# A change to a kernel

A Trainium2 kernel in raw Bass. Each change is traced through the code before it is run; then its result is given, and at the end why.

## The inputs

From the reference program:

~~~python
D_MODEL = 2048
BATCH = 1
SEQ = 1024
DEPTH = 2
CHUNK = 64
D_MIX = D_MODEL
POOL_WINDOWS = (2, 4, 8, 16)
A_WIDTH = D_MIX // 4
A_GROUP = A_WIDTH // len(POOL_WINDOWS)
B_WIDTH = D_MIX // 2
B_HEAD_DIM = 64
B_HEADS = B_WIDTH // B_HEAD_DIM
B_KV_HEADS = 2
B_WINDOW = 128
B_WINDOW_CHUNKS = B_WINDOW // CHUNK
ROPE_THETA = 500000.0
ROPE_DIM = B_HEAD_DIM // 4
C_WIDTH = D_MIX - A_WIDTH - B_WIDTH
C_HEAD_DIM = 64
C_HEADS = C_WIDTH // C_HEAD_DIM
C_LEFT_CHUNKS = 8
C_BAND_CHUNKS = C_LEFT_CHUNKS + 1
C_MAX_REL = 128
SPLIT_SIZES = (A_WIDTH, A_WIDTH,
               B_WIDTH, B_KV_HEADS * B_HEAD_DIM, B_KV_HEADS * B_HEAD_DIM, B_WIDTH,
               C_WIDTH, C_WIDTH, C_WIDTH, C_WIDTH)
D_IN = sum(SPLIT_SIZES)
VALUE_SLOTS = (0, 4, 8)
DEEPNORM_ALPHA = (2.0 * DEPTH) ** 0.25
DEEPNORM_BETA = (8.0 * DEPTH) ** -0.25
LN_EPS = 1e-5
NEG_INF = -1e30
kernel_name = "hybrid_pool_swa_chunkrel_deepnorm"
_drawn_inputs = setup_inputs
def setup_inputs(seed: int = 0) -> dict:
    key = jax.random.key(seed)
    ks = jax.random.split(key, 9)
    x = jax.random.normal(ks[0], (BATCH, SEQ, D_MODEL), jnp.float32)
    col_scale = []
    for i, s in enumerate(SPLIT_SIZES):
        col_scale.append(np.full((s,), DEEPNORM_BETA if i in VALUE_SLOTS else 1.0, np.float32))
    col_scale = jnp.asarray(np.concatenate(col_scale))
    w_in = jax.random.normal(ks[1], (DEPTH, D_MODEL, D_IN), jnp.float32) * (D_MODEL ** -0.5) * col_scale
    a_group_w = jax.random.normal(ks[2], (DEPTH, len(POOL_WINDOWS), A_GROUP, A_GROUP), jnp.float32) * (A_GROUP ** -0.5)
    a_scale = 1.0 + 0.1 * jax.random.normal(ks[3], (DEPTH, A_WIDTH), jnp.float32)
    b_sinks = 0.5 * jax.random.normal(ks[4], (DEPTH, B_HEADS), jnp.float32)
    c_rel_bias = 0.5 * jax.random.normal(ks[5], (DEPTH, C_HEADS, 2 * C_MAX_REL + 1), jnp.float32)
    w_out = jax.random.normal(ks[6], (DEPTH, D_MIX, D_MODEL), jnp.float32) * (D_MIX ** -0.5) * DEEPNORM_BETA
    ln_gain = 1.0 + 0.05 * jax.random.normal(ks[7], (DEPTH, D_MODEL), jnp.float32)
    ln_bias = 0.02 * jax.random.normal(ks[8], (DEPTH, D_MODEL), jnp.float32)
    return {"x": x, "w_in": w_in, "a_group_w": a_group_w, "a_scale": a_scale,
            "b_sinks": b_sinks, "c_rel_bias": c_rel_bias, "w_out": w_out,
            "ln_gain": ln_gain, "ln_bias": ln_bias}
def setup_inputs(seed=0):
    import zlib
    import numpy as np
    out = dict(_drawn_inputs(seed))
    spreads = {}
    factors = {'a_scale': 8.0, 'b_sinks': 8.0, 'c_rel_bias': 8.0}
    for name, (base, spread) in spreads.items():
        noise = np.random.default_rng([zlib.crc32(name.encode()), seed]).standard_normal(out[name].shape)
        drawn = base * np.exp(spread * noise) if base else spread * noise
        out[name] = __import__('jax').numpy.asarray(drawn.astype(out[name].dtype))
    for name, factor in factors.items():
        out[name] = (out[name] * factor).astype(out[name].dtype)
    return out
~~~

## The kernel

This version passes the check below. Parts that the changes do not touch are left out, as marked.

~~~python
from contextlib import ExitStack
import numpy as np
import concourse.bass as bass
from concourse import mybir
F32 = mybir.dt.float32
F32R = mybir.dt.float32r
ALU = mybir.AluOpType
ACT = mybir.ActivationFunctionType
AX = mybir.AxisListType.X
ds = bass.ds
P = 128
D = 2048
SEQ = 1024
DEPTH = 2
HALF = 512
STEPS = DEPTH * (SEQ // HALF)
KT = D // P
HD = 64
A_WIDTH = D // 4
A_GROUPS = 4
WINDOWS = (2, 4, 8, 16)
B_WIDTH = D // 2
B_HEADS = B_WIDTH // HD
B_TILES = B_HEADS // 2
C_WIDTH = D - A_WIDTH - B_WIDTH
C_PAIRS = C_WIDTH // P
CHUNK = 64
CHUNKS = HALF // CHUNK
TWOS = B_TILES // 2
C_KEYS = 640
NEAR = 256
MAX_REL = 128
ROPE_DIM = HD // 4
ROPE_THETA = 500000.0
SCALE = float(HD) ** -0.5
ALPHA = (2.0 * DEPTH) ** 0.25
LN_EPS = 1e-5
NEG_INF = -1e30
QT = HALF // P
UNIT = 512
RING = 4
FIRST = 7
AHEAD = 3
U_C = 24
U_KV = 8
U_B = 8
U_N = 16
# ... lines 48 to 50 left out
U_STEP = O0 + 4 * U_N
MIX_A, MIX_B, MIX_C = 0, A_GROUPS, A_GROUPS + B_TILES
MIX_ORDER = list(range(MIX_B)) + list(range(MIX_C, KT)) + list(range(MIX_B, MIX_C))
MIXES = 2 * C_PAIRS + B_TILES
ROTS = 1 + B_TILES
QS = C_PAIRS + ROTS
TZ = 384
X_AT = (1, 3, 5, 7, 9, 11, 13, 14)
X_LOAD = (6, 6, 9, 11, 13, 15, 17, 19)
LN_V = 1408
SWAP = [i + 8 if i < 8 else i - 8 if i < 16 else i for i in range(32)]
def build(nc, x, x_t, wall, a_gw, a_scale, sinks, rel_rev, ln_gain, ln_bias, rope_cos, rope_sin,
          pool_coef, pool_inv, out):
    with ExitStack() as ctx:
        def sb(name, shape, dt=F32):
            return ctx.enter_context(nc.sbuf_tensor(name, shape, dt))
        def next_address():
            return -(-nc.sbuf_base // 32) * 32
        def psum(name, shape):
            return ctx.enter_context(nc.psum_tensor(name, shape, F32))
        def sem(name):
            return ctx.enter_context(nc.semaphore(name))
        x1 = nc.dram_tensor("x1_scratch", (SEQ, D), F32, kind="Internal").ap()
        res_d = nc.dram_tensor("res_scratch", (4, P, QT, 512), F32, kind="Internal").ap()
        hist_d = nc.dram_tensor("hist_scratch", (C_PAIRS, P, 5, 512), F32, kind="Internal").ap()
        rel_d = nc.dram_tensor("bias_row_scratch", (DEPTH * 8, TZ), F32, kind="Internal").ap()
        tz_d = nc.dram_tensor("bias_rows_scratch", (DEPTH * 8, P * TZ), F32, kind="Internal").ap()
# ... lines 78 to 85 left out
        bk_at = next_address()
# ... lines 87 to 91 left out
        pt = sb("pt", [P, 5, 2, 2, P], F32R)
        pth, ptl = (pt[:, :, :, n, :] for n in range(2))
        prob = sb("prob", [P, 2, C_KEYS])
        res_at = next_address()
        res = sb("res", [P, QT, 512])
        gates = [sb("gate0", [P, HALF]), sb("gate1", [P, HALF])]
        gate = gates[0]
        tmp = sb("tmp", [P, HALF])
        av = sb("av", [P, 16 + HALF])
        s0 = sb("s0", [P, 16 + HALF])
        s1 = sb("s1", [P, 16 + HALF])
        brope = sb("brope", [P, 2, 512])
        ident = sb("ident", [P, P])
# ... lines 105 to 110 left out
        scale1 = sb("scale1", [P, 1])
# ... lines 112 to 126 left out
        cv = [m[:, MIX_B + 2:MIX_B + 4, :].rearrange("p a (b n) -> p (a b) n", n=P) for m in (mixh, mixl)]
        cq = [m[:, MIX_B + 6, :] for m in (mixh, mixl)]
        ya_h, ya_l = (m[:, MIX_B + 7, :] for m in (mixh, mixl))
        gw = nc.alloc_sbuf_tensor_at("gw", [P, P], F32, offset=bq_at)
        gwh, gwl = (bq0[:, 4 + 2 * n:5 + 2 * n, :, :].rearrange("p c h q -> p (c h q)") for n in range(2))
        c_att = nc.alloc_sbuf_tensor_at("c_att", [P, HALF], F32, offset=bk_at)
        c_low = nc.alloc_sbuf_tensor_at("c_low", [HD, HALF], F32, offset=bk_at + 4 * (HD + HALF))
        bq = [bq0[:, :, :, :], mixl[:, MIX_B + 6:MIX_B + 8, :].rearrange("p a n -> p (a n)")
              .rearrange("p (c h q) -> p c h q", c=CHUNKS, h=2)]
        att = nc.alloc_sbuf_tensor_at("att", [P, 2, HALF], F32, offset=x_at + 4 * HALF * (2 * KT + MIX_B + 6))
        bv = nc.alloc_sbuf_tensor_at("bv", [P, CHUNKS, 2, P], F32R, offset=res_at)
        stats = av[:, 0:QT * 4 * 6].rearrange("p (t c s) -> p t c s", t=QT, c=4)
        ROWS = [slice(HD * h, HD * (h + 1)) for h in range(2)]
# ... lines 140 to 143 left out
        acc = [psum("acc0", [P, 512]), psum("acc1", [P, 512])]
        sc = [psum("sc0", [P, 1024]), psum("sc1", [P, 1024])]
        pv = psum("pv", [P, 1024])
        c_out = [pv[:, 512 * t:512 * (t + 1)] for t in range(2)]
# ... lines 148 to 164 left out
        a_full = sem("a_full")
# ... lines 166 to 202 left out
        c_low_ok = sem("c_low_ok")
        c_fold = sem("c_fold")
# ... lines 205 to 214 left out
        tanh_ok = sem("tanh_ok")
        gate_ok = sem("gate_ok")
        prod_ok = sem("prod_ok")
        mixh_ok = sem("mixh_ok")
        mixl_ok = sem("mixl_ok")
# ... lines 220 to 241 left out
        def layer(it):
            return it // 2
        def half(it):
            return it % 2
        def x_rows(it):
            src = x if layer(it) == 0 else x1
            return src[half(it) * HALF:(half(it) + 1) * HALF, :]
        def transposed(it, n):
            return n + (16 * (it - 2) + 2)
        def x_taken(it, n):
            return (xl_ok, n + 16 * (it + 1)) if layer(it + 1) == 0 else (tr_full, transposed(it + 1, n))
        def last_rows(t, a, b):
            return sums[:, 4 * t:4 * t + 4, :].rearrange("p c n -> p (c n)")[:, a:b]
        def c_seen(it, j):
            return (0, 512 - C_KEYS // 2) if half(it) else (512 - P * j, 0)
        def unit(it, r):
            return r + it * U_STEP
        def probs(v):
            return last_prob if isinstance(v, int) and v == B_TILES - 1 else b_prob
# ... lines 261 to 264 left out
            def wait_alone(semaphore, value):
                sp.wait_ge(semaphore, value)
                sp.sem_inc(sp_step, 1)
            def load_unit(it, r, slot, at=None):
                sp.wait_ge(w_lo, unit(it, r) + 1)
                sp.dma_start(raw[:, slot, :], wall[layer(it), ds(r if at is None else at, 1)].rearrange("o p n -> (o p) n")
                             ).then_inc(w_raw[slot], 16)
            def load_ln(it, n):
                sp.wait_ge(res_out, 64 * (it + 1) + 16)
                sp.dma_start(res[:], res_d[ds(n, 1)].rearrange("o p t n -> (o p) t n")).then_inc(ln_in, 16)
                for slot, v in enumerate((ln_gain, ln_bias)):
                    sp.dma_start(prob[:, slot, 0:512], v[layer(it), ds(n, 1), :].to_broadcast([P, 512])
                                 ).then_inc(ln_in, 16)
            def store_ln(it, n):
                wait_alone(ln_ok, n + (4 * it + 1))
                dst = (x1 if layer(it) == 0 else out)[half(it) * HALF:(half(it) + 1) * HALF, :]
                sp.dma_start(dst.rearrange("(t p) (c n) -> c p t n", p=P, n=512)[ds(n, 1)]
                             .rearrange("o p t n -> (o p) t n"), res[:]).then_inc(ln_out, 16)
                wait_alone(ln_out, n * 16 + (64 * it + 16))
# ... lines 284 to 396 left out
        def _(pe):
            def mm(o, lhsT, rhs, start, stop):
                return nc.tensor.matmul(o, lhsT, rhs, start=start, stop=stop)
# ... lines 400 to 414 left out
            def transpose_x(g, bank):
                for b in range(4):
                    last = nc.tensor.transpose(bank[:, b * P:(b + 1) * P], prob[:, g % 2, b * P:(b + 1) * P], ident[:])
                last.then_inc(tr_full, 1)
            def transpose_values(bank):
                for b in range(QT):
                    last = nc.tensor.transpose(bank[:, b * P:(b + 1) * P], tmp[:, b * P:(b + 1) * P], ident[:])
                last.then_inc(vn_full, 1)
            def b_transpose_values():
                for c in range(CHUNKS):
                    last = nc.tensor.transpose(sc[1][:, P * c:P * (c + 1)], v_cols[:, CHUNK * c:CHUNK * c + P], ident[:])
                last.then_inc(vn_full, 1)
# ... lines 427 to 439 left out
            def c_transpose(it, p, j):
                c0 = 0 if half(it) else 512 - P * j
                for h in range(2):
                    pe.wait_ge(cs_prob, p * 8 + (8 * C_PAIRS * it + 2 * j + h + 1))
                    for b in range(c0 // P, 5):
                        cs = slice(b * P, (b + 1) * P)
                        last = nc.tensor.transpose(sc[h][:, cs], prob[:, h, cs], ident[:])
                    last.then_inc(ct_full, 1)
            def c_attend(it, p, j):
                pe.wait_ge(c_fold, p * 4 + (4 * C_PAIRS * it + j + 1))
                pe.wait_ge(ct_lo, p * 8 + (8 * C_PAIRS * it + 2 * j + 2 + 2))
                v0 = 0 if half(it) else 4 - j
                for h in range(2):
                    for v in range(v0, 5):
                        last = mm(c_out[j % 2][:, 2 * P * h:2 * P * (h + 1)], cv[h][:, j + v, :],
                                  pt[:, v, h, :, :].rearrange("p l q -> p (l q)"), v == v0, v == 4)
                last.then_inc(c_pv, 1)
# ... lines 457 to 469 left out
            def b_transpose(it, v, g):
                for u in range(2):
                    pe.wait_ge(bs_prob, v * 2 + (2 * B_TILES * it + u + 1))
                    for c in range(4):
                        last = nc.tensor.transpose(b_sc[g][:, u, c, :], probs(v)[:, u, c, :], ident[:])
                    last.then_inc(bt_full, 1)
            def b_attend(it, v, g):
                pe.wait_ge(prod_ok, MIXES * it + 2 * C_PAIRS + 2)
                pe.wait_ge(b_fold, v + (B_TILES * it + 1))
                for u in range(2):
                    pe.wait_ge(bt_lo, v * 2 + (2 * B_TILES * it + u + 1 + 4))
                    for c in range(4):
                        n = 4 * u + c
                        o = pv[:, P * n:P * (n + 1)]
                        mm(o, bv[:, n, g, :], b_pth[:, u, c, :], True, False)
                        last = mm(o, bv[:, n, g, :], b_ptl[:, u, c, :], False, True)
                last.then_inc(b_pv, 1)
            pe.wait_ge(ident_ok, 2)
            for it in range(STEPS):
# ... lines 489 to 495 left out
                    def quarter(s, bank, **how):
                        project(it, p * U_C + s, s % 4, acc[bank][:, :], s % RING, **how)
# ... lines 498 to 552 left out
                def second(s):
                    project(it, B0 + 4 + s, s, acc[1][:, :], s % RING)
# ... lines 555 to 560 left out
                with pe.Fori(0, TWOS - 1) as t:
                    def quarter(s):
                        project(it, t * (2 * U_B) + (B0 + U_B + s), s % 4, acc[s // 4 % 2][:, :], s % RING)
# ... lines 564 to 571 left out
                    pe.wait_ge(rope_raw, t * 2 + (ROTS * it + 3))
                    pe.wait_ge(gate_ok, t * 2 + (MIXES * it + 2 * C_PAIRS + 1))
                    quarter(4)
                    quarter(5)
# ... lines 576 to 593 left out
                def gate_unit(s):
                    project(it, O0 - U_B + s, s % 4, acc[s // 4][:, :], s % RING)
                pe.wait_ge(gate_ok, MIXES * it + 2 * C_PAIRS + B_TILES - 2)
                for s in range(4):
                    gate_unit(s)
                b_transpose(it, B_TILES - 2, 0)
                pe.wait_ge(gate_ok, MIXES * it + 2 * C_PAIRS + B_TILES - 1)
                gate_unit(4)
                b_attend(it, B_TILES - 2, 0)
# ... lines 603 to 607 left out
                pe.wait_ge(rope_raw, ROTS * (it + 1))
                pe.wait_ge(gate_ok, MIXES * (it + 1))
                pe.wait_ge(mixl_ok, 16 * it + 15)
                with pe.Fori(0, 2) as m:
                    for n in range(2):
# ... lines 613 to 617 left out
                        for k in range(KT):
                            u = n * U_N + k
                            pe.wait_ge(w_lo, unit(it, m * (2 * U_N) + (O0 + u)) + (1 + RING))
                            if k >= KT - 2:
                                pe.wait_ge(mixl_ok, 16 * it + k + 2)
                            for t in range(QT):
                                if k == 0:
                                    pe.wait_ge(out_free, m * 8 + (16 * it + 4 * n + t + 1))
                                    if n == 0 and t == QT - 1:
                                        pe.wait_ge(gate_ok, MIXES * (it + 1) + 1)
                                ts = slice(t * P, (t + 1) * P)
                                kt = MIX_ORDER[k]
# ... lines 630 to 646 left out
        def _(act):
            def copy(o, i, scale=1.0):
                return nc.scalar.activation(o, i, ACT.Copy, scale=scale)
            def split(it, r, slot):
                u = unit(it, r) + AHEAD
                slot = (slot + AHEAD) % RING
                split_at(u, slot)
            def split_at(u, slot):
                act.wait_ge(w_raw[slot], (u - slot) * (16 // RING) + 16)
                act.wait_ge(w_used, u + 1)
                copy(wh[:, slot, :], raw[:, slot, :]).then_inc(w_hi, 1)
            def used(it, r):
                act.wait_ge(w_used, unit(it, r) + (1 + RING))
            def mix_hi(count, tile):
                act.wait_ge(prod_ok, count + 2)
                copy(mixh[:, ds(tile, 1), :].rearrange("p o n -> p (o n)"), tmp[:]).then_inc(mixh_ok, 1)
            def tanh_gate(bank):
                nc.scalar.activation(tmp[:], acc[bank][:, :], ACT.Tanh, scale=0.5).then_inc(tanh_ok, 1)
            def x_hi_tile(tile, source):
                copy(xh[:, ds(tile, 1), :].rearrange("p o n -> p (o n)"), source).then_inc(xh_ok, 1)
            def x_hi(it, m, gg):
                bank, t = odd_banks[gg % 4], 2 * m + gg // 4
                act.wait_ge(tr_full, transposed(it, m * 8 + gg + 1))
                copy(xh[:, 4 * (gg % 4):4 * (gg % 4) + 4, ds(t * P, P)],
                     bank.rearrange("p (k q) -> p k q", k=4)).then_inc(xh_ok, 1)
            for q in range(4):
                split_at(q, q)
                for k in range(4 * q, 4 * q + 4):
                    act.wait_ge(x0_in[k], 16)
                    copy(xh[:, k, :], x_in[:, k, :]).then_inc(xh_ok, 1)
            def queries_hi(q, source, scale=1.0):
                for h in range(2):
                    last = copy(q[h][ROWS[h], :], source[ROWS[h], :], scale)
                return last
            def keys_hi(k, source):
                for h in range(2):
                    for rows in ROWS:
                        last = copy(k[h][rows, :], source[ROWS[h], :])
                return last
            def c_exp(it, p, j):
                c0, at = c_seen(it, j)
                for h in range(2):
                    act.wait_ge(cs_max, p * 8 + (8 * C_PAIRS * it + 2 * j + h + 1))
                    nc.scalar.activation(prob[:, h, c0:C_KEYS], sc[h][:, at:at + C_KEYS - c0], ACT.Exp,
                                         bias=nmax[:, h, 0:1], accum_out=psums[:, h, 0:1]).then_inc(cs_exp, 1)
                    if h == 0 and j:
                        c_low_rows(it, p, j - 1)
            def c_low_rows(it, p, j):
                act.wait_ge(c_pv, p * 4 + (4 * C_PAIRS * it + j + 1))
                act.wait_ge(c_fold, p * 4 + (4 * C_PAIRS * it + j + 2))
                copy(c_low[:, :], c_out[j % 2][HD:P, :]).then_inc(c_low_ok, 1)
            def c_hi(it, p, j):
                b0 = 0 if half(it) else 4 - j
                for h in range(2):
                    act.wait_ge(ct_full, p * 8 + (8 * C_PAIRS * it + 2 * j + h + 1))
                    copy(pth[:, b0:5, h, :], sc[h][:, b0 * P:5 * P].rearrange("p (b q) -> p b q", q=P)).then_inc(ct_hi, 1)
            def b_queries_hi(h, source):
                for g in range(2):
                    last = copy(bq[g][ROWS[g], :, h, :], source[ROWS[g], :].rearrange("p (c q) -> p c q", c=CHUNKS))
                return last
            def b_exp(it, v, g, u):
                n = 2 * g + u
                act.wait_ge(bs_max, v * 2 + (2 * B_TILES * it + u + 1))
                if not (isinstance(v, int) and v == B_TILES - 1):
                    act.wait_ge(bt_full, v * 2 + 2 * B_TILES * it)
                else:
                    act.wait_ge(rope_ok, (B_TILES + 1) * (it + 1))
                nc.scalar.activation(esink[:, n, :], nmax[:, n, :], ACT.Exp, bias=sink1[:, g, 0:1])
                for c in range(4):
                    last = nc.scalar.activation(probs(v)[:, u, c, :], b_sc[g][:, u, c, :], ACT.Exp, bias=nmax[:, n, c:c + 1],
                                                accum_out=psums[:, n, c:c + 1])
                last.then_inc(bs_exp, 1)
            def b_hi(it, v, g):
                for u in range(2):
                    act.wait_ge(bt_full, v * 2 + (2 * B_TILES * it + u + 1))
                    copy(b_pth[:, u, :, :], b_sc[g][:, u, :, :]).then_inc(bt_hi, 1)
            def b_low_rows(it, v):
                act.wait_ge(b_pv, v + (B_TILES * it + 1))
                act.wait_ge(b_fold, v + (B_TILES * it + 1))
                for u in range(2):
                    last = copy(b_low[u], b_out[HD:P, 4 * u:4 * u + 4, :, :])
                last.then_inc(b_low_ok, 1)
            def rope_copy(it, n, bank, scale):
                if isinstance(n, int) and n == 0:
                    act.wait_ge(ayl_ok, C_PAIRS * (it + 1))
                else:
                    act.wait_ge(bq_ok, n + ROTS * it)
                copy(s0[:, 0:HALF], acc[bank][:, :], scale).then_inc(rope_raw, 1)
            def b_query(it, i, bank):
                rope_copy(it, i + 1, bank, SCALE)
                act.wait_ge(rope_ok, i + ((B_TILES + 1) * it + 2))
                b_queries_hi(bank, s0[:, 0:HALF]).then_inc(qh_ok, 1)
            for it in range(STEPS):
                nb = 16 * it
# ... lines 741 to 746 left out
                with act.Fori(0, C_PAIRS) as p:
                    def slot(s):
                        split(it, p * U_C + s, s % RING)
# ... lines 750 to 752 left out
                    used(it, p * U_C + 3)
                    copy(av[:, 16:16 + HALF], acc[0][:, :]).then_inc(av_ok, 1)
                    slot(5)
                    slot(6)
                    act.wait_ge(gw_in, p * 16 + (16 * pc + 16))
                    copy(gwh, gw[:]).then_inc(gwh_ok, 1)
                    slot(7)
                    act.wait_ge(mixl_ok, p * 2 + (nb + 1))
                    if it == 0:
                        act.wait_ge(rel_out, 16)
                    used(it, p * U_C + 7)
                    copy(tmp[:], acc[1][:, :]).then_inc(vt_ok, 1)
                    slot(8)
                    slot(9)
                    act.wait_ge(ay_ok, p + (pc + 1))
                    copy(ya_h, s0[:, 16:16 + HALF]).then_inc(ayh_ok, 1)
                    act.wait_ge(vn_full, p + ((C_PAIRS + 1) * it + 1))
                    for h in range(2):
# ... lines 771 to 774 left out
                    used(it, p * U_C + 11)
                    keys_hi([k[:, HALF:2 * HALF] for k in ck], acc[0]).then_inc(kh_ok, 1)
                    slot(12)
                    slot(13)
                    slot(14)
                    slot(15)
                    used(it, p * U_C + 15)
                    queries_hi(cq, acc[1], SCALE).then_inc(qh_ok, 1)
                    slot(16)
                    slot(17)
# ... lines 785 to 791 left out
                    used(it, p * U_C + 19)
                    tanh_gate(0)
                    slot(21)
                    c_exp(it, p, 2)
                    slot(22)
                    c_hi(it, p, 2)
                    mix_hi(p * 2 + (nb + 1), p + MIX_A)
                    slot(23)
                    c_exp(it, p, 3)
                    c_hi(it, p, 3)
                    used(it, p * U_C + 23)
                    act.wait_ge(mixl_ok, p * 2 + (nb + 1 + 1))
                    tanh_gate(1)
                    slot(24)
                    c_low_rows(it, p, 3)
                    slot(25)
                    mix_hi(p * 2 + (nb + 2), p + MIX_C)
                    if not half(it):
# ... lines 810 to 824 left out
                act.wait_ge(rope_ok, (B_TILES + 1) * it + 2)
                keys_hi([k[:, HD:] for k in bk], s0[:, 0:HALF]).then_inc(qh_ok, 1)
                split(it, KV0 + 10, 2)
                split(it, KV0 + 11, 3)
# ... lines 829 to 831 left out
                else:
                    copy(v_cols[:, 0:HD], ident[:, 0:HD], scale=0.0)
                    copy(v_tail[:], v_bank[:, HALF - HD:HALF])
                copy(v_cols[:, HD:HD + HALF], v_bank).then_inc(vt_ok, 1)
                split(it, B0 + 4, 0)
                if it:
                    act.wait_ge(ln_out, 64 * it)
                act.wait_ge(vn_full, (C_PAIRS + 1) * (it + 1))
                copy(bv[:, :, :, 0:HD], vn_bank).then_inc(vh_ok, 1)
                for s in range(5, 8):
                    split(it, B0 + s, s % RING)
                used(it, B0 + 7)
                b_query(it, 1, 1)
                with act.Fori(0, TWOS - 1) as t:
                    def slot(s):
                        split(it, t * (2 * U_B) + (B0 + U_B + s), s % RING)
# ... lines 848 to 865 left out
                    b_query(it, t * 2 + 3, 1)
                    slot(10)
                    slot(11)
                    b_hi(it, t * 2 + 1, 1)
                    slot(12)
                    used(it, t * (2 * U_B) + (B0 + U_B + 11))
                    act.wait_ge(mixl_ok, t * 2 + (nb + 2 * C_PAIRS + 1))
                    tanh_gate(0)
                    slot(13)
                    b_low_rows(it, t * 2 + 1)
                    mix_hi(t * 2 + (nb + 2 * C_PAIRS + 1), t * 2 + MIX_B)
                    slot(14)
                    slot(15)
                    used(it, t * (2 * U_B) + (B0 + U_B + 15))
                    act.wait_ge(mixl_ok, t * 2 + (nb + 2 * C_PAIRS + 2))
                    tanh_gate(1)
                    mix_hi(t * 2 + (nb + 2 * C_PAIRS + 2), t * 2 + (MIX_B + 1))
                last = B_TILES - 1
                def gate_slot(s):
                    split(it, O0 - U_B + s, s % RING)
                gate_slot(0)
# ... lines 887 to 889 left out
                gate_slot(2)
                b_exp(it, last, 1, 0)
                gate_slot(3)
                b_exp(it, last, 1, 1)
                gate_slot(4)
                used(it, O0 - U_B + 3)
                act.wait_ge(mixl_ok, nb + 2 * C_PAIRS + B_TILES - 1)
                tanh_gate(0)
                b_hi(it, last - 1, 0)
                gate_slot(5)
                b_low_rows(it, last - 1)
                gate_slot(6)
                b_hi(it, last, 1)
                gate_slot(7)
                used(it, O0 - 1)
                act.wait_ge(gate_ok, MIXES * (it + 1))
                tanh_gate(1)
                b_low_rows(it, last)
                for n in range(2):
                    mix_hi(nb + 15 + n, MIX_B + last - 1 + n)
                with act.Fori(0, 2) as m:
                    for s in range(2 * U_N):
# ... lines 912 to 932 left out
        def _(pool):
# ... lines 934 to 945 left out
            for t in range(QT):
                cols = last_rows(t, LN_V, D)
                pool.wait_ge(ln_unit, t + 1)
                nc.gpsimd.tensor_tensor(cols, cols, gain_all[:, LN_V:D], ALU.mult).then_inc(pool_step, 1)
                pool.wait_ge(pool_step, t + 1)
                nc.gpsimd.tensor_tensor(cols, cols, bias_all[:, LN_V:D], ALU.add).then_inc(ln_end_p, 1)
        @block.vector
        def _(dv):
            V = nc.vector
            count = [0, 0]
            def section(value):
                count[0], count[1] = value, 0
            def V_(ins):
                count[1] += 1
                ins.then_inc(dve, 1)
                dv.wait_ge(dve, count[0] + count[1])
# ... lines 962 to 971 left out
            def lo(o, whole, hi):
                return V.tensor_tensor(o, whole, hi.bitcast(F32), ALU.subtract)
            def keys_lo(o, whole, hi):
                for h in range(2):
                    last = lo(o[ROWS[h], :], whole[ROWS[h], :], hi[h][ROWS[h], :])
                return last
            def queries_lo(q, whole, scale):
                for h in range(2):
                    last = V.scalar_tensor_tensor(q[h][ROWS[1 - h], :], whole[ROWS[h], :], scale,
                                                  q[h][ROWS[h], :].bitcast(F32), ALU.mult, ALU.subtract)
                return last
            def x_lo(idx, gg, bank, t):
                dv.wait_ge(xh_ok, idx + 1)
                piece = (slice(None), slice(4 * (gg % 4), 4 * (gg % 4) + 4), ds(t * P, P))
                lo(xl[piece], bank.rearrange("p (k q) -> p k q", k=4), xh[piece]).then_inc(xl_ok, 1)
            def gate_ready(n, bank, to=gate):
                dv.wait_ge(tanh_ok, n)
                V.scalar_tensor_tensor(to[:], tmp[:], 1.0, acc[bank][:, :], ALU.add, ALU.mult).then_inc(gate_ok, 1)
            def mix_lo(n, tile):
                dv.wait_ge(mixh_ok, n)
                t = mixh[:, ds(tile, 1), :].rearrange("p o n -> p (o n)")
                lo(mixl[:, ds(tile, 1), :].rearrange("p o n -> p (o n)"), tmp[:], t).then_inc(mixl_ok, 1)
            def c_add(it, p, j):
                dv.wait_ge(c_low_ok, p * 4 + (4 * C_PAIRS * it + j + 1))
                V_(V.tensor_tensor(c_low[:, :], c_out[j % 2][0:HD, :], c_low[:, :], ALU.add))
                sums_ = c_low[:, :].rearrange("p (h l q) -> p h l q", h=2, l=2)
                for h in range(2):
                    last = V.tensor_tensor(c_att[ROWS[h], P * j:P * (j + 1)], sums_[:, h, 0, :], sums_[:, h, 1, :], ALU.add)
                last.then_inc(c_fold, 1)
            def attention_product(gates):
                dv.wait_ge(gate_ok, gates + 1)
                V.scalar_tensor_tensor(tmp[:], c_att[:, :], 0.5, gate[:], ALU.mult, ALU.mult).then_inc(prod_ok, 1)
            def c_max(it, p, j):
                c0, at = c_seen(it, j)
                end = at + C_KEYS - c0
                for h in range(2):
                    s = sc[h]
                    dv.wait_ge(cs_full, p * 8 + (8 * C_PAIRS * it + 2 * j + h + 1))
                    if half(it):
                        V.memset(s[HD:P, at:at + CHUNK], NEG_INF)
                    near = min(NEAR, end - at)
                    V_(V.tensor_tensor(s[:, end - near:end], s[:, end - near:end],
                                       brope[:, 1, NEAR * (h + 1) - near:NEAR * (h + 1)], ALU.add))
                    V.tensor_reduce(nmax[:, h, 0:1], s[:, at:end], AX, ALU.max, negate=True).then_inc(cs_max, 1)
            def c_normalise(it, p, j):
                c0 = 0 if half(it) else 512 - P * j
                for h in range(2):
                    dv.wait_ge(cs_exp, p * 8 + (8 * C_PAIRS * it + 2 * j + h + 1))
                    V_(V.reciprocal(rinv[:, h, 0:1], psums[:, h, 0:1]))
                    V.tensor_scalar(prob[:, h, c0:C_KEYS], prob[:, h, c0:C_KEYS], rinv[:, h, 0:1], None, ALU.mult
                                    ).then_inc(cs_prob, 1)
            def c_lo(it, p, j):
                b0 = 0 if half(it) else 4 - j
                for h in range(2):
                    dv.wait_ge(ct_hi, p * 8 + (8 * C_PAIRS * it + 2 * j + h + 1))
                    lo(ptl[:, b0:5, h, :], sc[h][:, b0 * P:5 * P].rearrange("p (b q) -> p b q", q=P), pth[:, b0:5, h, :]
                       ).then_inc(ct_lo, 1)
            def b_queries_lo(h, whole):
                for g in range(2):
                    w = whole[ROWS[g], :].rearrange("p (c q) -> p c q", c=CHUNKS)
                    last = lo(bq[g][ROWS[1 - g], :, h, :], w, bq[g][ROWS[g], :, h, :])
                return last
            def b_max(it, v, g):
                for u in range(2):
                    n = 2 * g + u
                    dv.wait_ge(bs_full, v * 2 + (2 * B_TILES * it + u + 1))
                    if half(it) == 0 and u == 0:
                        V_(V.memset(b_sc[g][:, 0, 0, 0:CHUNK], NEG_INF))
                    V_(V.tensor_reduce(mx[:, n, :], b_sc[g][:, u, :, :], AX, ALU.max, negate=True))
                    V.tensor_scalar(nmax[:, n, :], mx[:, n, :], sink1[:, g, 1:2], None, ALU.min).then_inc(bs_max, 1)
            def b_normalise(it, v, g):
                for u in range(2):
                    n = 2 * g + u
                    dv.wait_ge(bs_exp, v * 2 + (2 * B_TILES * it + u + 1))
                    V_(V.tensor_tensor(mx[:, n, :], psums[:, n, :], esink[:, n, :], ALU.add))
                    V_(V.reciprocal(rinv[:, n, :], mx[:, n, :]))
                    r = rinv[:, n, :].rearrange("p (c o) -> p c o", o=1).to_broadcast([P, 4, P])
                    V.tensor_tensor(probs(v)[:, u, :, :], probs(v)[:, u, :, :], r, ALU.mult).then_inc(bs_prob, 1)
            def b_lo(it, v, g):
                for u in range(2):
                    dv.wait_ge(bt_hi, v * 2 + (2 * B_TILES * it + u + 1))
                    lo(b_ptl[:, u, :, :], b_sc[g][:, u, :, :], b_pth[:, u, :, :]).then_inc(bt_lo, 1)
            def b_add(it, v, g):
                dv.wait_ge(b_low_ok, v + (B_TILES * it + 1))
                for u in range(2):
                    for h in range(2):
                        o = att[ROWS[g], h, 256 * u:256 * (u + 1)].rearrange("p (c q) -> p c q", c=4)
                        last = V.tensor_tensor(o, b_out[0:HD, 4 * u:4 * u + 4, h, :], b_low[u][:, :, h, :], ALU.add)
                last.then_inc(b_fold, 1)
            def b_product(it, i, n):
                dv.wait_ge(gate_ok, i + (MIXES * it + 2 * C_PAIRS + 2))
                dv.wait_ge(b_fold, i - n + (B_TILES * it + 3))
                V.scalar_tensor_tensor(tmp[:], att[:, n, :], 0.5, gates[n][:], ALU.mult, ALU.mult).then_inc(prod_ok, 1)
            def sinks_of(it, i):
                for g in range(2):
                    for h in range(2):
                        last = V.tensor_copy(sink1[ROWS[h], g, 0:1], sink_s[ROWS[h], layer(it), ds(i + h, 1), g])
                V_(last)
                V_(V.tensor_scalar(sink1[:, :, 1:2], sink1[:, :, 0:1], -1.0, None, ALU.mult))
            def rotate(n):
                dv.wait_ge(rope_raw, n)
                x_, y_ = s0[:, 0:HALF], s1[:, 0:HALF]
                V.tensor_tensor(y_, x_, brope[:, 0, :], ALU.mult)
                V_(V.stream_shuffle(x_, x_, SWAP))
                V_(V.tensor_tensor(x_, x_, brope[:, 1, :], ALU.mult))
                V.tensor_tensor(x_, x_, y_, ALU.add).then_inc(rope_ok, 1)
            def rotated_query(n, h):
                dv.wait_ge(qh_ok, n)
                b_queries_lo(h, s0[:, 0:HALF]).then_inc(bq_ok, 1)
            def centre(it, n):
                dv.wait_ge(ln_in, n * 48 + (192 * it + 48))
                for t in range(QT):
                    last = V.tensor_scalar(res[:, t, :], res[:, t, :], mv[:, t, 0:1], rstd[:, t:t + 1],
                                           ALU.subtract, ALU.mult)
                V_(last)
            def gain_and_bias():
                for slot, op in ((0, ALU.mult), (1, ALU.add)):
                    v = prob[:, slot, 0:512].rearrange("p (o n) -> p o n", o=1).to_broadcast([P, QT, 512])
                    last = V.tensor_tensor(res[:], res[:], v, op)
                    if slot == 0:
                        V_(last)
                last.then_inc(ln_ok, 1)
            def first_lo(k):
                dv.wait_ge(xh_ok, k + 1)
                lo(xl[:, k, :], x_in[:, k, :], xh[:, k, :]).then_inc(xl_ok, 1)
# ... lines 1097 to 1099 left out
            section(0)
            V.tensor_copy(tmp[0:DEPTH * 8, 0:127], tmp[0:DEPTH * 8, 127:128].to_broadcast([DEPTH * 8, 127])).then_inc(rel_ok, 1)
            for k in range(4, KT):
                first_lo(k)
# ... lines 1104 to 1106 left out
            for it in range(STEPS):
                pc, nb = C_PAIRS * it, 16 * it
                per_c = 27 + (2 if it else 0) - half(it)
                with dv.Fori(0, C_PAIRS) as p:
# ... lines 1111 to 1116 left out
                    else:
                        V_(V.memset(av[:, 0:16], 0.0))
                    dv.wait_ge(av_ok, p + (pc + 1))
                    N = 16 + HALF
                    V_(V.tensor_tensor(s0[:, 1:N], av[:, 1:N], av[:, 0:N - 1], ALU.add))
# ... lines 1122 to 1127 left out
                    else:
# ... lines 1129 to 1131 left out
                        V.scalar_tensor_tensor(s0[:, 32:N], s1[:, 32:N], coef1[:, 3:4], av[:, 32:N], ALU.mult, ALU.subtract
                                               ).then_inc(ay_ok, 1)
                    dv.wait_ge(gwh_ok, p + (pc + 1))
                    lo(gwl, gw[:], gwh).then_inc(gwl_ok, 1)
                    if it:
                        centre(it - 1, p)
                    dv.wait_ge(ayh_ok, p + (pc + 1))
                    lo(ya_l, s0[:, 16:N], ya_h).then_inc(ayl_ok, 1)
                    dv.wait_ge(vh_ok, p + ((C_PAIRS + 1) * it + 1))
# ... lines 1141 to 1143 left out
                    last.then_inc(v_ok, 1)
                    dv.wait_ge(bias_in, p * 16 + (16 * pc + 16))
                    for h in range(2):
                        cs = slice(NEAR * h, NEAR * (h + 1))
# ... lines 1148 to 1152 left out
                    if it:
                        gain_and_bias()
                    dv.wait_ge(kh_ok, p + (pc + 1))
                    keys_lo(ck_l[:, HALF:2 * HALF], acc[0], [k[:, HALF:2 * HALF] for k in ck]).then_inc(k_ok, 1)
                    dv.wait_ge(qh_ok, p + ((C_PAIRS + B_TILES + 1) * it + 1))
                    queries_lo(cq, acc[1], SCALE).then_inc(q_ok, 1)
                    dv.wait_ge(bias_ok, p + (pc + 2))
                    c_max(it, p, 0)
                    c_normalise(it, p, 0)
                    c_lo(it, p, 0)
                    c_max(it, p, 1)
                    c_normalise(it, p, 1)
                    c_add(it, p, 0)
                    c_lo(it, p, 1)
                    gate_ready(p * 2 + ((2 * C_PAIRS + B_TILES) * it + 1), 0)
                    c_max(it, p, 2)
                    c_normalise(it, p, 2)
                    c_add(it, p, 1)
                    c_lo(it, p, 2)
                    dv.wait_ge(a_full, p + (pc + 1))
                    V.scalar_tensor_tensor(tmp[:], acc[0][:, :], scale1[:], gate[:], ALU.mult, ALU.mult).then_inc(prod_ok, 1)
                    mix_lo(p * 2 + (nb + 1), p + MIX_A)
                    c_max(it, p, 3)
                    c_normalise(it, p, 3)
                    c_add(it, p, 2)
                    c_lo(it, p, 3)
                    gate_ready(p * 2 + ((2 * C_PAIRS + B_TILES) * it + 2), 1)
                    c_add(it, p, 3)
                    dv.wait_ge(c_fold, p * 4 + (4 * pc + 4 + 2))
                    attention_product(p * 2 + (MIXES * it + 2))
                    mix_lo(p * 2 + (nb + 2), p + MIX_C)
                    if not half(it):
                        dv.wait_ge(hist_out, p * 32 + (32 * C_PAIRS * layer(it) + 32))
# ... lines 1186 to 1204 left out
                dv.wait_ge(vh_ok, (C_PAIRS + 1) * (it + 1))
                lo(bv[:, :, :, HD:P], vn_bank, bv[:, :, :, 0:HD]).then_inc(v_ok, 1)
                rotate(ROTS * it + 3)
                rotated_query(QS * it + C_PAIRS + 3, 1)
                total += count[1]
                def mix_lo_of(i):
                    mix_lo(i + (nb + 2 * C_PAIRS + 1), i + MIX_B)
                def gate_of(i, n):
                    gate_ready(i + (MIXES * it + 2 * C_PAIRS + 1), n, gates[n])
                per_t = 2 + 2 * (2 + 1 - half(it)) + 2 * 4 + 2 * 2
                def two_tiles(i, pending):
                    sinks_of(it, i)
                    b_max(it, i, 0)
                    if pending:
                        mix_lo_of(i - 1)
                    b_max(it, i + 1, 1)
                    b_normalise(it, i, 0)
                    rotate(i + (ROTS * it + 4))
                    rotated_query(i + (QS * it + C_PAIRS + 4), 0)
                    b_lo(it, i, 0)
                    b_normalise(it, i + 1, 1)
                    b_add(it, i, 0)
                    rotate(i + (ROTS * it + 5))
                    rotated_query(i + (QS * it + C_PAIRS + 5), 1)
                    b_lo(it, i + 1, 1)
                    gate_of(i, 0)
                    b_add(it, i + 1, 1)
                    b_product(it, i, 0)
                    mix_lo_of(i)
                    gate_of(i + 1, 1)
                    b_product(it, i + 1, 1)
# ... lines 1236 to 1257 left out
                mix_lo_of(i)
                dv.wait_ge(mixl_ok, nb + 2 * C_PAIRS + B_TILES)
                b_product(it, i + 1, 1)
                mix_lo_of(i + 1)
                total += count[1]
                def summed(t, c):
                    return res[:, t, :] if it + 1 < STEPS else sums[:, ds(4 * t + c, 1), :].rearrange("p o n -> p (o n)")
                with dv.Fori(0, 2) as m:
                    for n in range(2):
# ... lines 1267 to 1276 left out
                        def statistics(t):
                            dv.wait_ge(out_free, c * 4 + (16 * it + t + 1 + 8))
                            V.bn_stats(stats[:, t, ds(c, 1), :].rearrange("p o s -> p (o s)"), summed(t, c)).then_inc(res_ok, 1)
                        for t in range(QT):
# ... lines 1281 to 1284 left out
                            V.scalar_tensor_tensor(summed(t, c), res[:, t, :], ALPHA, (even_banks, odd_banks)[n][t],
                                                   ALU.mult, ALU.add).then_inc(out_free, 1)
                            if it + 1 == STEPS and t:
                                statistics(t - 1)
# ... lines 1289 to 1294 left out
                V_(last)
                V.tensor_scalar(veps[:], mv[:, :, 1], LN_EPS, None, ALU.add).then_inc(ln_var, 1)
                dv.wait_ge(ln_sqrt, it + 1)
                V_(V.reciprocal(sq2[:], sq[:]))
# ... lines 1299 to 1303 left out
            section(total)
            V.scalar_tensor_tensor(shift[:], mv[:, :, 0], -1.0, rstd[:], ALU.mult, ALU.mult).then_inc(ln_rstd, 1)
            dv.wait_ge(ln_in, 48 * 4 * (STEPS - 1) + 32)
            for t in range(QT):
# ... lines 1308 to 1315 left out
    def tile(v, i):
        return v[i * P:(i + 1) * P]
    def heads(v, i):
        return np.concatenate([v[i * HD:(i + 1) * HD], v[(i + B_TILES) * HD:(i + B_TILES + 1) * HD]])
# ... lines 1320 to 1361 left out
def kernel(x, w_in, a_group_w, a_scale, b_sinks, c_rel_bias, w_out, ln_gain, ln_bias):
# ... lines 1363 to 1368 left out
    for name, a in given.items():
        a = np.ascontiguousarray(a)
        arrays[f"in_{name}"] = a
        args[name] = nc.dram_tensor(f"in_{name}", a.shape, mybir.dt.from_np(a.dtype), kind="ExternalInput").ap()
    out = nc.dram_tensor("out", (SEQ, D), F32, kind="ExternalOutput").ap()
# ... lines 1374 to 1377 left out
~~~

## The check

Each version is built for the chip and then run in the instruction-level simulator with its race detector on. The run must end, and the outputs must be finite and agree with the reference within bounds. A version can fail by a data race, a semaphore race, a deadlock, NaN or inf, wrong values, a read of memory that it has not written, or a refusal by the build. The simulator fills memory that was never written with NaN and refuses most reads of bytes that still belong to an earlier tile.

## Change 1, to the kernel above

~~~diff
--- before.py
+++ after.py
@@ -95,7 +95,6 @@
         res_at = next_address()
         res = sb("res", [P, QT, 512])
         gates = [sb("gate0", [P, HALF]), sb("gate1", [P, HALF])]
-        gate = gates[0]
         tmp = sb("tmp", [P, HALF])
         av = sb("av", [P, 16 + HALF])
         s0 = sb("s0", [P, 16 + HALF])
@@ -130,7 +129,7 @@
         gw = nc.alloc_sbuf_tensor_at("gw", [P, P], F32, offset=bq_at)
         gwh, gwl = (bq0[:, 4 + 2 * n:5 + 2 * n, :, :].rearrange("p c h q -> p (c h q)") for n in range(2))
         c_att = nc.alloc_sbuf_tensor_at("c_att", [P, HALF], F32, offset=bk_at)
-        c_low = nc.alloc_sbuf_tensor_at("c_low", [HD, HALF], F32, offset=bk_at + 4 * (HD + HALF))
+        c_low = nc.alloc_sbuf_tensor_at("c_low", [P, HALF], F32, offset=bk_at + 4 * (HD + HALF))
         bq = [bq0[:, :, :, :], mixl[:, MIX_B + 6:MIX_B + 8, :].rearrange("p a n -> p (a n)")
               .rearrange("p (c h q) -> p c h q", c=CHUNKS, h=2)]
         att = nc.alloc_sbuf_tensor_at("att", [P, 2, HALF], F32, offset=x_at + 4 * HALF * (2 * KT + MIX_B + 6))
@@ -661,7 +660,7 @@
                 act.wait_ge(prod_ok, count + 2)
                 copy(mixh[:, ds(tile, 1), :].rearrange("p o n -> p (o n)"), tmp[:]).then_inc(mixh_ok, 1)
             def tanh_gate(bank):
-                nc.scalar.activation(tmp[:], acc[bank][:, :], ACT.Tanh, scale=0.5).then_inc(tanh_ok, 1)
+                nc.scalar.activation(gates[bank][:], acc[bank][:, :], ACT.Tanh, scale=0.5).then_inc(tanh_ok, 1)
             def x_hi_tile(tile, source):
                 copy(xh[:, ds(tile, 1), :].rearrange("p o n -> p (o n)"), source).then_inc(xh_ok, 1)
             def x_hi(it, m, gg):
@@ -693,8 +692,8 @@
                         c_low_rows(it, p, j - 1)
             def c_low_rows(it, p, j):
                 act.wait_ge(c_pv, p * 4 + (4 * C_PAIRS * it + j + 1))
-                act.wait_ge(c_fold, p * 4 + (4 * C_PAIRS * it + j + 2))
-                copy(c_low[:, :], c_out[j % 2][HD:P, :]).then_inc(c_low_ok, 1)
+                act.wait_ge(c_fold, p * 4 + (4 * C_PAIRS * it + j + 1))
+                copy(c_low[ROWS[j % 2], :], c_out[j % 2][HD:P, :]).then_inc(c_low_ok, 1)
             def c_hi(it, p, j):
                 b0 = 0 if half(it) else 4 - j
                 for h in range(2):
@@ -795,12 +794,11 @@
                     c_exp(it, p, 2)
                     slot(22)
                     c_hi(it, p, 2)
-                    mix_hi(p * 2 + (nb + 1), p + MIX_A)
                     slot(23)
                     c_exp(it, p, 3)
                     c_hi(it, p, 3)
+                    mix_hi(p * 2 + (nb + 1), p + MIX_A)
                     used(it, p * U_C + 23)
-                    act.wait_ge(mixl_ok, p * 2 + (nb + 1 + 1))
                     tanh_gate(1)
                     slot(24)
                     c_low_rows(it, p, 3)
@@ -869,7 +867,6 @@
                     b_hi(it, t * 2 + 1, 1)
                     slot(12)
                     used(it, t * (2 * U_B) + (B0 + U_B + 11))
-                    act.wait_ge(mixl_ok, t * 2 + (nb + 2 * C_PAIRS + 1))
                     tanh_gate(0)
                     slot(13)
                     b_low_rows(it, t * 2 + 1)
@@ -877,7 +874,6 @@
                     slot(14)
                     slot(15)
                     used(it, t * (2 * U_B) + (B0 + U_B + 15))
-                    act.wait_ge(mixl_ok, t * 2 + (nb + 2 * C_PAIRS + 2))
                     tanh_gate(1)
                     mix_hi(t * 2 + (nb + 2 * C_PAIRS + 2), t * 2 + (MIX_B + 1))
                 last = B_TILES - 1
@@ -893,7 +889,6 @@
                 b_exp(it, last, 1, 1)
                 gate_slot(4)
                 used(it, O0 - U_B + 3)
-                act.wait_ge(mixl_ok, nb + 2 * C_PAIRS + B_TILES - 1)
                 tanh_gate(0)
                 b_hi(it, last - 1, 0)
                 gate_slot(5)
@@ -902,7 +897,6 @@
                 b_hi(it, last, 1)
                 gate_slot(7)
                 used(it, O0 - 1)
-                act.wait_ge(gate_ok, MIXES * (it + 1))
                 tanh_gate(1)
                 b_low_rows(it, last)
                 for n in range(2):
@@ -984,23 +978,25 @@
                 dv.wait_ge(xh_ok, idx + 1)
                 piece = (slice(None), slice(4 * (gg % 4), 4 * (gg % 4) + 4), ds(t * P, P))
                 lo(xl[piece], bank.rearrange("p (k q) -> p k q", k=4), xh[piece]).then_inc(xl_ok, 1)
-            def gate_ready(n, bank, to=gate):
+            def gate_ready(n, bank):
                 dv.wait_ge(tanh_ok, n)
-                V.scalar_tensor_tensor(to[:], tmp[:], 1.0, acc[bank][:, :], ALU.add, ALU.mult).then_inc(gate_ok, 1)
+                g = gates[bank]
+                V.scalar_tensor_tensor(g[:], g[:], 1.0, acc[bank][:, :], ALU.add, ALU.mult).then_inc(gate_ok, 1)
             def mix_lo(n, tile):
                 dv.wait_ge(mixh_ok, n)
                 t = mixh[:, ds(tile, 1), :].rearrange("p o n -> p (o n)")
                 lo(mixl[:, ds(tile, 1), :].rearrange("p o n -> p (o n)"), tmp[:], t).then_inc(mixl_ok, 1)
             def c_add(it, p, j):
                 dv.wait_ge(c_low_ok, p * 4 + (4 * C_PAIRS * it + j + 1))
-                V_(V.tensor_tensor(c_low[:, :], c_out[j % 2][0:HD, :], c_low[:, :], ALU.add))
-                sums_ = c_low[:, :].rearrange("p (h l q) -> p h l q", h=2, l=2)
+                low = c_low[ROWS[j % 2], :]
+                V_(V.tensor_tensor(low, c_out[j % 2][0:HD, :], low, ALU.add))
+                sums_ = low.rearrange("p (h l q) -> p h l q", h=2, l=2)
                 for h in range(2):
                     last = V.tensor_tensor(c_att[ROWS[h], P * j:P * (j + 1)], sums_[:, h, 0, :], sums_[:, h, 1, :], ALU.add)
                 last.then_inc(c_fold, 1)
-            def attention_product(gates):
-                dv.wait_ge(gate_ok, gates + 1)
-                V.scalar_tensor_tensor(tmp[:], c_att[:, :], 0.5, gate[:], ALU.mult, ALU.mult).then_inc(prod_ok, 1)
+            def attention_product(made):
+                dv.wait_ge(gate_ok, made + 1)
+                V.scalar_tensor_tensor(tmp[:], c_att[:, :], 0.5, gates[1][:], ALU.mult, ALU.mult).then_inc(prod_ok, 1)
             def c_max(it, p, j):
                 c0, at = c_seen(it, j)
                 end = at + C_KEYS - c0
@@ -1162,21 +1158,21 @@
                     c_lo(it, p, 0)
                     c_max(it, p, 1)
                     c_normalise(it, p, 1)
-                    c_add(it, p, 0)
                     c_lo(it, p, 1)
                     gate_ready(p * 2 + ((2 * C_PAIRS + B_TILES) * it + 1), 0)
                     c_max(it, p, 2)
                     c_normalise(it, p, 2)
-                    c_add(it, p, 1)
                     c_lo(it, p, 2)
-                    dv.wait_ge(a_full, p + (pc + 1))
-                    V.scalar_tensor_tensor(tmp[:], acc[0][:, :], scale1[:], gate[:], ALU.mult, ALU.mult).then_inc(prod_ok, 1)
-                    mix_lo(p * 2 + (nb + 1), p + MIX_A)
+                    c_add(it, p, 0)
                     c_max(it, p, 3)
                     c_normalise(it, p, 3)
+                    dv.wait_ge(a_full, p + (pc + 1))
+                    V.scalar_tensor_tensor(tmp[:], acc[0][:, :], scale1[:], gates[0][:], ALU.mult, ALU.mult).then_inc(prod_ok, 1)
+                    c_lo(it, p, 3)
+                    c_add(it, p, 1)
+                    mix_lo(p * 2 + (nb + 1), p + MIX_A)
+                    gate_ready(p * 2 + ((2 * C_PAIRS + B_TILES) * it + 2), 1)
                     c_add(it, p, 2)
-                    c_lo(it, p, 3)
-                    gate_ready(p * 2 + ((2 * C_PAIRS + B_TILES) * it + 2), 1)
                     c_add(it, p, 3)
                     dv.wait_ge(c_fold, p * 4 + (4 * pc + 4 + 2))
                     attention_product(p * 2 + (MIXES * it + 2))
@@ -1210,7 +1206,7 @@
                 def mix_lo_of(i):
                     mix_lo(i + (nb + 2 * C_PAIRS + 1), i + MIX_B)
                 def gate_of(i, n):
-                    gate_ready(i + (MIXES * it + 2 * C_PAIRS + 1), n, gates[n])
+                    gate_ready(i + (MIXES * it + 2 * C_PAIRS + 1), n)
                 per_t = 2 + 2 * (2 + 1 - half(it)) + 2 * 4 + 2 * 2
                 def two_tiles(i, pending):
                     sinks_of(it, i)
~~~

### Trace

1. Hunks in order.
 - Name `gate` is removed.
 - `c_low` grows from 64 to 128 partitions at the same offset and the same 2048 bytes per partition.
 - `tanh_gate` writes `gates[bank]`, no longer `tmp`.
 - `c_low_rows` uses half `ROWS[j % 2]` and waits `c_fold` for j+1, no longer j+2.
 - `mix_hi` for tile A moves behind `c_hi(3)`.
 - Four `mixl_ok` waits and one `gate_ok` wait before `tanh_gate` go.
 - `gate_ready` works in place. `c_add` uses the half. `attention_product` reads `gates[1]`.
 - On Vector, the `c_add` calls, product A, `mix_lo` A and `gate_ready(…, 0/1)` are reordered. `gate_of` drops an argument.

2. Base of `c_fold`. After four adds the Vector queue waits `p * 4 + (4 * pc + 4 + 2)`. At p=0, it=0 that is 6, so two increments must precede the loop. The code that gives them is not printed; this wait, unchanged and passed, fixes the base at 2. After k adds the semaphore holds 2+k.

3. Does the looser wait let `c_low` be overwritten while it is read? `c_low_rows(j)` needs 4p+j+1.
 - j=0, p=0: needs 1, and nothing was read before.
 - j=1: needs 2, at once; the upper half is fresh.
 - j=2: needs 3, so add 0 is done, the last reader of the lower half.
 - j=3: needs 4, so add 1 is done, the last reader of the upper half.
 - p=1, j=0: needs 5, so three adds are done, and add 2 was the lower half's last reader. j=1: needs 6, all four done.
 - p=3, j=3 of the last step follows the same rule.
 Closed by the parity of the half.

4. PSUM `c_out`. PE's `c_attend(j)` waits `c_fold` 4p+j+1, the same count, so add j-2 has finished reading bank j%2. Scalar's read of that bank precedes that add through `c_low_ok`. Could Scalar's `c_low_rows(j)` meet Vector's add on one bank? Add j waits for `c_low_ok` j+1, and add j-1 is on the other bank. Add j-2 is covered by the count. No collision.

5. Legality of `c_add` for odd j. Inputs: `c_out[1][0:HD]` in PSUM from partition 0, and `low` in SBUF from partition 64. The Trainium skill's VectorE page states the refusal for SBUF inputs with different start partitions; here only one input is in SBUF, and one is in PSUM, within the limit of one. The two sums take both inputs from `low`, both from 64, and write `c_att[ROWS[h]]`. Input at 64 with output at 0 already occurs in `queries_lo` at h=1. The first op passes through `V_`, so its result is complete before the sums read it. Shapes: 64 by 512 into h=2, l=2, q=128. Legal.

6. What lies under the new upper half of `c_low`? `bk` is declared in lines left out. `c_att` already covers all partitions of the first 2048 bytes at `bk_at`, and `c_low` starts HD+HALF floats on, at the second key tensor. `keys_hi` rewrites both row groups of both tensors after the C loop. The tail columns 0:HD were already destroyed on rows 0:64 of that tensor and on all rows of the first, so some restore exists. Whether it covers the upper rows of the second cannot be read, though `keys_hi` treats both row groups alike. A remaining doubt.

7. Counts of `V_`. Each `c_add` still makes one `V_` and none is added, so `per_c` stays correct; reordering alters no total.

8. Is there a cycle in the C loop? Vector's new order is followed.
 - `c_lo(1)`, `gate_ready(0)`: Scalar's `tanh_gate(0)` follows `used(…19)`, before `c_exp(2)`.
 - `c_lo(2)`, then add 0: `c_low_ok` 1 comes inside `c_exp(1)`.
 - `c_max(3)`: PE's `c_attend(2)` needs `c_fold` 3, given by add 0. Scalar's `c_low_rows(2)` inside `c_exp(3)` needs that attend; add 0 stands before `c_max(3)`, so it arrives.
 - `c_normalise(3)`, then `a_full`: the old code needed it before `c_max(3)`, so PE can deliver it.
 - `c_lo(3)` needs `ct_hi` from `c_hi(3)`, which needs `cs_prob`, already given.
 - Add 1 has `c_low_ok` 2 from `c_exp(2)`. `mix_lo` A needs `mix_hi` A, right behind `c_hi(3)`, and product A is already issued.
 - `gate_ready(1)` needs `tanh_gate(1)`, next on Scalar. Add 2 has its rows from `c_exp(3)`; add 3 needs `c_low_rows(3)`, after `tanh_gate(1)`; its `c_pv` needs `c_attend(3)`, released by add 1.
 No cycle in printed code. Lines 498 to 552 of PE are left out; a PE wait there on product A before the scores of j=3 would matter.

9. Is `acc[0]` rewritten before the later product A reads it? The next projection into it is behind lines left out. PE's `c_attend(3)` waits for add 1, which now follows product A on Vector, so anything PE issues after that attend is ordered.

10. Are the gates safe without the removed waits? `tanh_gate(0)` at p+1 overwrites `gates[0]`, last read by product A of p; Scalar's `mix_hi` A waited `prod_ok` 2p+nb+3, with base 2 (as `b_attend` shows), which is that product. `gates[1]` is last read by the attention product; `mix_hi` C waited nb+2p+4. In B trip t, both `mix_hi` calls wait for products 2t and 2t+1 before trip t+1 rewrites either gate. The first B trip follows `mix_hi` C of p=3. The last pair, tiles 6 and 7, follows the calls for 4 and 5. Each bank gets its own gate buffer, so the `gate_ok` wait between the last two tanhs guarded only `tmp`. Closed.

11. Who touches `tmp` now? The value copy waits `mixl_ok` 2p+nb+1, all earlier mixes done. PE's transposes finish before `vh_ok`, which Vector waits for before product A. `attention_product` overwrites after `mix_lo` A, itself behind `mixh_ok`, so Scalar's read is over. B products follow the previous `mix_lo` in the same way.

12. Read after write on gates. `gate_ready` waits `tanh_ok` before the in-place op. Product A reads `gates[0]` after many `V_` waits on later Vector work. `attention_product` waits `gate_ok` 2p+3 with base 1, which is `gate_ready(1)`. `b_product` waits 8+i+2, its own gate.

13. Weighing. Every printed dependence closes. The riskiest new access is Scalar's write of the upper half of `c_low` under a wait one lower; `act.wait_ge(c_fold, … + j + 1)` with alternating halves closes its reuse. Doubts remain only in the key-tail restore and the PE order in lines left out. The forecast is that it passes.

Verdict before the run: it passes the check (chance of passing: 82 in 100).

### Result

The version passed the check. It also gave the right result on a Trainium2 chip.

## Why change 1 passed

A near version deadlocked:

~~~text
DeadlockException: Deadlock detected!
simulate(): machine quiescent with 22 timeline(s) still parked — deadlock:
  Core 0: ACT waits for DVE, DVE waits for ACT.
  The program has branches, so an instruction said to be still to come may never run.
  Core 0: ACT is stuck at I-20213 (FusedRegOps, just before kernel.py:648): prod_ok (Sem176) is 2 and must be >= 3. DVE I-159
~~~

From that version to this one:

~~~diff
--- before.py
+++ after.py
@@ -795,8 +795,8 @@
                     slot(22)
                     c_hi(it, p, 2)
-                    mix_hi(p * 2 + (nb + 1), p + MIX_A)
                     slot(23)
                     c_exp(it, p, 3)
                     c_hi(it, p, 3)
+                    mix_hi(p * 2 + (nb + 1), p + MIX_A)
                     used(it, p * U_C + 23)
                     tanh_gate(1)
~~~

The easiest place to break is the handoff between `mix_hi(p * 2 + (nb + 1), p + MIX_A)` on Scalar and product A on Vector. The change moves product A behind `c_normalise(it, p, 3)`, which waits for `cs_exp` of j=3. Only Scalar's `c_exp(it, p, 3)` gives that. In the passing version `mix_hi` A comes after `c_exp(it, p, 3)` and `c_hi(it, p, 3)`, so Vector can reach the product before Scalar waits for it.

The near version leaves `mix_hi` A before them. At p=0, it=0 it executes `act.wait_ge(prod_ok, count + 2)` with count 1, so it needs 3, while the base is 2. The message reads "prod_ok (Sem176) is 2 and must be >= 3", with "ACT waits for DVE, DVE waits for ACT". Scalar therefore never issues `c_exp(it, p, 3)`. Vector's wait is cut off in the message; likely it is the one for `cs_exp` in `c_normalise(it, p, 3)`. The rule comes from the code and the message: an in-order queue must not wait for a result whose producer needs something later on that same queue.

The halves of `c_low` hold through their parity: `c_fold` at 4p+j+1 means that the last reader of that half is done.

The trace in hindsight. The forecast was right. Step 8 decided it: it follows Vector's new order and places `mix_hi` A "right behind `c_hi(3)`, and product A is already issued". It does not say that the old place of `mix_hi` would deadlock. Steps 3, 4 and 10 close the reuse of `c_low`, `c_out` and the gates. Steps 2, 6, 8 and 9 rested partly on left-out lines: the two first `c_fold` increments, the restore of the key tail, and PE's order in the C loop. The passing run settles for the simulator that these cause no failure there, and the separate chip run gave the right result.

To carry over. When a product is moved later on one engine's in-order queue, check that every wait for it on the other engine also stands behind the work that the product's new predecessors need, here `c_exp(it, p, 3)` before `mix_hi` A.
